# A change to a kernel

A Trainium2 kernel in raw Bass. Each change is traced through the code before it is run; then its result is given, and at the end why.

## The inputs

From the reference program:

~~~python
D_MODEL = 1024
BATCH = 1
SEQ = 512
DEPTH = 2
GRID_W = 64
EPS = 1e-6
ROPE_THETA = 10000.0
BLOCK = 128
A_HEADS = 4
A_DK = 128
A_DV = 128
A_CONV = 5
A_CHUNK = 64
A_CONV_CH = 2 * A_HEADS * A_DK + A_HEADS * A_DV
HD = 64
B_HEADS = 4
B_KV = 2
WINDOW = 128
C_HEADS = 4
C_KV = 2
PROJ_SIZES = (A_CONV_CH, A_HEADS * A_DV, 2 * A_HEADS, 2 * A_HEADS,
              B_HEADS * HD, B_KV * HD, B_KV * HD,
              C_HEADS * HD, C_KV * HD, C_KV * HD)
PROJ_DIM = 3088
MIX_WIDTH = A_HEADS * A_DV + B_HEADS * HD + C_HEADS * HD
N_EXPERTS = 16
CAP_FACTOR = 2
D_EXPERT = 1024
kernel_name = "hybrid_parallel_heads_ec_moe_encoder"
_drawn_inputs = setup_inputs
def setup_inputs(seed: int = 0) -> dict:
    key = jax.random.key(seed)
    ks = jax.random.split(key, 20)
    f32 = jnp.float32
    def nrm(k, shape, scale):
        return jax.random.normal(k, shape, f32) * scale
    x = nrm(ks[0], (BATCH, SEQ, D_MODEL), 1.0)
    norm1_g = 1.0 + nrm(ks[1], (DEPTH, D_MODEL), 0.02)
    w_in = nrm(ks[2], (DEPTH, D_MODEL, PROJ_DIM), D_MODEL ** -0.5)
    conv_w = nrm(ks[3], (DEPTH, A_CONV, A_CONV_CH), A_CONV ** -0.5)
    a_log = jnp.log(jax.random.uniform(ks[4], (DEPTH, 2, A_HEADS), f32, 1.0, 16.0))
    dt = jnp.exp(jax.random.uniform(ks[5], (DEPTH, 2, A_HEADS), f32, math.log(1e-3), math.log(1e-1)))
    dt_bias = dt + jnp.log(-jnp.expm1(-dt))
    a_norm_g = 1.0 + nrm(ks[6], (DEPTH, A_DV), 0.02)
    b_qnorm_g = 1.0 + nrm(ks[7], (DEPTH, HD), 0.02)
    b_knorm_g = 1.0 + nrm(ks[8], (DEPTH, HD), 0.02)
    b_sink = nrm(ks[9], (DEPTH, B_HEADS), 0.5)
    c_qnorm_g = 1.0 + nrm(ks[10], (DEPTH, HD), 0.02)
    c_knorm_g = 1.0 + nrm(ks[11], (DEPTH, HD), 0.02)
    w_out = nrm(ks[12], (DEPTH, MIX_WIDTH, D_MODEL), MIX_WIDTH ** -0.5)
    norm2_g = 1.0 + nrm(ks[13], (DEPTH, D_MODEL), 0.02)
    w_router = nrm(ks[14], (DEPTH, D_MODEL, N_EXPERTS), D_MODEL ** -0.5)
    w_gate = nrm(ks[15], (DEPTH, N_EXPERTS, D_MODEL, D_EXPERT), D_MODEL ** -0.5)
    w_up = nrm(ks[16], (DEPTH, N_EXPERTS, D_MODEL, D_EXPERT), D_MODEL ** -0.5)
    w_down = nrm(ks[17], (DEPTH, N_EXPERTS, D_EXPERT, D_MODEL), D_EXPERT ** -0.5)
    return {"x": x, "norm1_g": norm1_g, "w_in": w_in, "conv_w": conv_w,
            "a_log": a_log, "dt_bias": dt_bias, "a_norm_g": a_norm_g,
            "b_qnorm_g": b_qnorm_g, "b_knorm_g": b_knorm_g, "b_sink": b_sink,
            "c_qnorm_g": c_qnorm_g, "c_knorm_g": c_knorm_g, "w_out": w_out,
            "norm2_g": norm2_g, "w_router": w_router, "w_gate": w_gate,
            "w_up": w_up, "w_down": w_down}
def setup_inputs(seed=0):
    import zlib
    import numpy as np
    out = dict(_drawn_inputs(seed))
    spreads = {}
    factors = {'a_norm_g': 3.273,
     'b_qnorm_g': 8.0,
     'b_knorm_g': 8.0,
     'b_sink': 8.0,
     'c_qnorm_g': 8.0,
     'c_knorm_g': 8.0}
    for name, (base, spread) in spreads.items():
        noise = np.random.default_rng([zlib.crc32(name.encode()), seed]).standard_normal(out[name].shape)
        drawn = base * np.exp(spread * noise) if base else spread * noise
        out[name] = __import__('jax').numpy.asarray(drawn.astype(out[name].dtype))
    for name, factor in factors.items():
        out[name] = (out[name] * factor).astype(out[name].dtype)
    return out
~~~

## The kernel

This version passes the check below. Parts that the changes do not touch are left out, as marked.

~~~python
from contextlib import ExitStack
import numpy as np
import concourse.bass as bass
from concourse import mybir
ALU = mybir.AluOpType
ACT = mybir.ActivationFunctionType
F32 = mybir.dt.float32
F32R = mybir.dt.float32r
U32 = mybir.dt.uint32
AX = mybir.AxisListType.X
P = 128
EPS = 1e-6
LAYERS = 2
SEQ = 512
D = 1024
TT = SEQ // P
KD = D // P
HA = 4
NQKV = 3 * HA
PROJ = 3088
REST = PROJ - NQKV * P
HD = 64
HB = 4
NSLOT = 12
NE = 16
CAP = 2 * SEQ // NE
DE = 1024
Z0, BA0, AT0 = 0, 512, 528
VOFF = 384
GROUPS = 7
RW = REST // 4
PIECE = 2048
RAW_A = 3
SPLIT = 3
N_IN = 2 * GROUPS
N_OUT = 4
SCALE = HD ** -0.5
RAW_M = 6
PAIRS = NE // 2
PER = 12
TURN = 2 * PER
GATE, UP, DOWN = range(3)
STREAM = [(GATE, 0), (UP, 0), (GATE, 1), (DOWN, 0), (UP, 1), (DOWN, 1)]
POOL_SLOTS = (5,)
LOADS_A = (N_IN + N_OUT) // RAW_A
CONST_COLS = dict(ident=P, cum=2 * P, level=7 * P, window=3 * P, cos=2 * TT * HD, sin=2 * TT * HD,
                  iota=SEQ, tokid=TT)
def constants():
    p = np.arange(P)
    c = {"ident": np.eye(P)}
    c["cum"] = np.stack([p[:, None] <= p[None, :], p[:, None] >= p[None, :]], 1).reshape(P, -1)
    c["level"] = np.stack([(p[:, None] >> (l + 1) == p[None, :] >> (l + 1))
                           & (p[:, None] >> l != p[None, :] >> l) for l in range(7)], 1).reshape(P, -1)
# ... lines 54 to 58 left out
    def table(pos, dim):
        inv = f(10000.0) ** (-np.arange(0, dim, 2, dtype=f) / f(dim))
        ang = pos.astype(f)[:, None] * inv[None, :]
        sign = np.concatenate([-np.ones(dim // 2), np.ones(dim // 2)])
        ang = np.concatenate([ang, ang], -1)
        return np.cos(ang), np.sin(ang) * sign
# ... lines 65 to 72 left out
def const_at(name):
    at = 0
    for k, n in CONST_COLS.items():
        if k == name:
            return at, n
        at += n
ROW_COLS = dict(a_log=8, dt_bias=8, a_norm=P, gains=4 * HD, sink=HB)
ROWS = sum(ROW_COLS.values())
COLS = KD + NQKV * 5
def bc(ap, axis, shape):
    return ap.unsqueeze(axis).to_broadcast(shape)
def bass_hybrid_encoder(nc, x, rows, cols, norm2, w_in, w_out, w_router, w_gate, w_up, w_down, consts, out):
    ctx = ExitStack()
    with ctx:
        def sem(name):
            return ctx.enter_context(nc.semaphore(name))
        def sb(name, shape, dt=F32, at=None):
            return (at or ctx).enter_context(nc.sbuf_tensor(name, shape, dt))
        X = sb("X", [P, TT, D])
# ... lines 92 to 105 left out
        QT, KT = (sb(n, [P, HA, SEQ], at=one) for n in ("QT", "KT"))
        KN, VN_ = (sb(n, [P, TT, HA, P], at=one) for n in ("KN", "VA"))
        one.close()
        MH, ML = (sb(n, [P, KD, SEQ], F32R, at=mixer) for n in ("MH", "ML"))
        one = ExitStack()
        HH, HL = (sb(n, [P, KD, SEQ], F32R, at=one) for n in ("HH", "HL"))
        one.close()
        AQ = sb("AQ", [P, 6, SEQ], at=mixer)
        AW = sb("AW", [P, 3, 768], at=mixer)
        O = sb("O", [P, TT, HA, P], at=mixer)
        junk = sb("junk", [P, 2 * KD * SEQ - 6 * SEQ - 3 * 768 - TT * HA * P], at=mixer)[:, 0:512]
        one = ExitStack()
        XN = sb("XN", [P, TT, D], at=one)
        one.close()
        PR = sb("PR", [P, TT, REST], at=mixer)
        one = ExitStack()
        XP = sb("XP", [P, 2, SEQ + 4], at=one)
        VD = sb("VD", [P, HA, SEQ], at=one)
        one.close()
        OB = sb("OB", [P, TT, 2 * HB * HD], at=mixer)
        S = sb("S", [P, 2, HA, P], at=mixer)
# ... lines 127 to 132 left out
        GN = sb("GN", [P, NSLOT, HD], at=mixer)
# ... lines 134 to 136 left out
        EH, EL = (sb(n, [P, TT, D], F32R) for n in ("EH", "EL"))
        idx_rows = sb("idx_rows", [P, (NE + 2) * CAP])
        sel = sb("sel", [P, TT, 2 * CAP], F32R)
        XE = sb("XE", [P, KD, 2, P], F32R)
        selT = sb("selT", [P, SEQ])
        norm2_row = sb("norm2_row", [P, D])
        one = ExitStack()
        HT = sb("HT", [P, KD, SEQ], at=one)
        one.close()
        GU = sb("GU", [P, 2, DE])
        YT = sb("YT", [CAP, D])
        YE = sb("YE", [P, D])
# ... lines 149 to 151 left out
        SG = sb("SG", [P, DE // P, CAP])
        HM = sb("HM", [P, DE // P, CAP])
        HP = sb("HP", [P, DE // P, P], F32R)
        iota = sb("iota", [P, SEQ])
# ... lines 156 to 165 left out
        slot_gate = sb("slot_gate", [P, NE])
        gate_now = sb("gate_now", [P, 2])
        st2 = sb("st2", [P, 32])
        ps = ctx.enter_context(nc.psum_tensor("ps", [P, 8, 512], F32))
        used = [0]
        def small(*shape):
            n = int(np.prod(shape))
            v = st[:, used[0]:used[0] + n]
            used[0] += n
            if len(shape) == 2:
                return v.rearrange("p (a b) -> p a b", b=shape[1])
            if len(shape) == 3:
                return v.rearrange("p (a b c) -> p a b c", b=shape[1], c=shape[2])
            return v
# ... lines 180 to 219 left out
        oa_sq, oa_var, oa_std, z_exp, oa_done = (sem(n) for n in ("oa_sq", "oa_var", "oa_std", "z_exp", "oa_done"))
        mix_T, mix_hi, mix_lo, x_added = (sem(n) for n in ("mix_T", "mix_hi", "mix_lo", "x_added"))
        e_in, fold_set, e_sq, e_var, e_std, h_done, e_hi, e_lo, hT2_done, hT2_evac = (sem(n) for n in (
            "e_in", "fold_set", "e_sq", "e_var", "e_std", "h_done", "e_hi", "e_lo", "hT2_done", "hT2_evac"))
        logit_done, logit_max, logit_exp, aff_done, affT_done, chosen, chosen_T, spread_done, rows_done, top_ready = (sem(n) for n in (
            "logit_done", "logit_max", "logit_exp", "aff_done", "affT_done", "chosen", "chosen_T", "spread_done", "rows_done", "top_ready"))
        m_hi, m_lo, m_lo_pool, m_pass = (sem(n) for n in ("m_hi", "m_lo", "m_lo_pool", "m_pass"))
        sel_done, selT_done, gathered, xe_evac = (sem(n) for n in ("sel_done", "selT_done", "gathered", "xe_evac"))
        gu_evac, folded, sg_done, hm_done, hp_hi, hp_lo = (sem(n) for n in ("gu_evac", "folded", "sg_done", "hm_done", "hp_hi", "hp_lo"))
        yt_done, ye_done, scattered = (sem(n) for n in ("yt_done", "ye_done", "scattered"))
        slot_free = sem("slot_free")
        def piece_view(t, n):
            if n >= N_IN:
                return t[:, :].rearrange("p (k c) -> p k c", k=2)
            w = 512 if n < 2 * 3 else RW
            return t[:, 0:4 * w].rearrange("p (k c) -> p k c", k=4)
        def piece_dram(L, n):
            if n >= N_IN:
                m = n - N_IN
                return w_out[bass.ds(L, 1), m * 2 * P:(m + 1) * 2 * P, :].rearrange("l (k p) c -> p (l k) c", p=P)
            g, half = divmod(n, 2)
            c0, w = (g * 512, 512) if g < 3 else (NQKV * P + (g - 3) * RW, RW)
            return w_in[bass.ds(L, 1), half * 4 * P:(half + 1) * 4 * P, c0:c0 + w].rearrange("l (k p) c -> p (l k) c", p=P)
        UNITS = [(s, qt, h) for s in range(2) for qt in range(TT) for h in range(HB)]
        def key_tiles(s, qt):
            return range(max(0, qt - 1), min(TT, qt + 2)) if s == 0 else range(TT)
        def tile_of(d, t):
            return t if d == 0 else TT - 1 - t
        def win(u):
            return delta[u % 2]["DM"][:, :, :].rearrange("p a b -> p (a b)")
        def prob(u):
            return delta[u % 2]["NT"][:, :, :].rearrange("p a b -> p (a b)")
        def probT(u):
            return delta[u % 2]["NM"][:, :, :].rearrange("p a b -> p (a b)")
        def rounds(eng, n):
            eng.wait_ge(raw_full[n % RAW_A], 16 * (n // RAW_A + 1))
            if n >= SPLIT:
                m = n - SPLIT
                eng.wait_ge(passes, 4 * (m + 1) if m < N_IN else 4 * N_IN + 8 * (m - N_IN + 1))
            nc.scalar.activation(piece_view(whi[n % SPLIT], n), piece_view(raw[n % RAW_A], n), ACT.Copy).then_inc(hi_done, 1)
        def rests(eng, n):
            eng.wait_ge(hi_done, n + 1)
            nc.vector.tensor_tensor(piece_view(wlo[n % SPLIT], n), piece_view(raw[n % RAW_A], n),
                                    piece_view(whi[n % SPLIT], n), ALU.subtract).then_inc(lo_done, 1)
        def expert_dram(L, g, q):
            (m, e), j = STREAM[q // 4], q % 4
            w = (w_gate, w_up, w_down)[m]
            return w[bass.ds(L, 1), bass.ds(g * 2 + e, 1), j * 2 * P:(j + 1) * 2 * P, :].rearrange("l e (k p) c -> p (l e k) c", p=P)
        def two(t):
            return t[:, :].rearrange("p (k c) -> p k c", k=2)
        def by_pool(q):
            return q % RAW_M in POOL_SLOTS
        def dve_split(q):
            return sum(not by_pool(p) for p in range(q + 1))
        DVE_TURN, POOL_TURN = dve_split(TURN - 1), TURN - dve_split(TURN - 1)
        def wait_split(eng, g, q):
            if by_pool(q):
                eng.wait_ge(m_lo_pool, g * POOL_TURN + (q + 1 - dve_split(q)))
            else:
                eng.wait_ge(m_lo, g * DVE_TURN + dve_split(q))
        def expert_rounds(eng, g, q):
            slot = q % RAW_M
            eng.wait_ge(raw_full[slot], (g * (TURN // RAW_M) + (q // RAW_M + 1 + (LOADS_A if slot < RAW_A else 0))) * 16)
            eng.wait_ge(m_pass, g * TURN + (q + 1))
            nc.scalar.activation(whi[q % SPLIT][:, :], raw[slot][:, :], ACT.Copy).then_inc(m_hi, 1)
        def expert_rests(eng, g, q):
            eng.wait_ge(m_hi, g * TURN + (q + 1))
            o, a, b = wlo[q % SPLIT][:, :], raw[q % RAW_M][:, :], whi[q % SPLIT][:, :]
            if by_pool(q):
                nc.gpsimd.tensor_tensor(o, a, b, ALU.subtract).then_inc(m_lo_pool, 1)
            else:
                nc.vector.tensor_tensor(o, a, b, ALU.subtract).then_inc(m_lo, 1)
        with nc.Block() as block:
            @block.sync
            def _(sp):
                sp.dma_start(X[:, :, :], x.rearrange("o (t p) d -> p (o t) d", p=P)).then_inc(s_init, 16)
                a, n = const_at("ident")
                sp.dma_start(ident[:, :], consts[:, a:a + n]).then_inc(s_init, 16)
                sp.wait_ge(s_init, 32)
                sp.wait_ge(ones_set, 1)
            @block.gpsimd
            def _(pool):
                nc.gpsimd.memset(ones[:, :], 1.0).then_inc(ones_set, 1)
        with nc.Fori(0, LAYERS) as L:
            with nc.Block() as block:
                @block.sync
                def _(sp):
                    for n in range(2):
                        sp.dma_start(piece_view(raw[n], n), piece_dram(L, n)).then_inc(raw_full[n % RAW_A], 16)
                    sp.dma_start(row[:, :], rows[bass.ds(L, 1), :].to_broadcast([P, ROWS])).then_inc(par_in, 16)
                    sp.dma_start(col[:, :], cols[bass.ds(L, 1), :, :].rearrange("l p c -> p (l c)")).then_inc(par_in, 16)
                    for name, dst in (("cum", cum[:, :, :]), ("level", level[:, :, :]), ("window", window[:, :]),
                                      ("cos", cosT[:, :, :, :]), ("sin", sinT[:, :, :, :])):
                        a, n = const_at(name)
                        src = consts[:, a:a + n]
                        if name in ("cum", "level"):
                            src = src.rearrange("p (a b) -> p a b", b=P)
                        elif name != "window":
                            src = src.rearrange("p (a b c) -> p a b c", b=TT, c=HD)
                        sp.dma_start(dst, src).then_inc(const_in, 16)
                    for n in range(2, N_IN + N_OUT):
                        if n >= RAW_A:
                            sp.wait_ge(lo_done, n - RAW_A + 1)
                        sp.dma_start(piece_view(raw[n % RAW_A], n), piece_dram(L, n)).then_inc(raw_full[n % RAW_A], 16)
                    for i in range(RAW_A):
                        sp.wait_ge(lo_done, N_IN + N_OUT - RAW_A + i + 1)
                        sp.dma_start(two(raw[i]), expert_dram(L, 0, i)).then_inc(raw_full[i], 16)
                    sp.wait_ge(x_added, 8)
                    sp.dma_start(norm2_row[:, :], norm2[bass.ds(L, 1), :].to_broadcast([P, D])).then_inc(e_in, 16)
                    sp.dma_start(router[:, :, :], w_router[bass.ds(L, 1), :, :].rearrange("l (k p) e -> p (l k) e", p=P)).then_inc(e_in, 16)
                    for name, dst in (("iota", iota[:, :]), ("tokid", tokid[:, :])):
                        a, n = const_at(name)
                        sp.dma_start(dst, consts[:, a:a + n]).then_inc(e_in, 16)
                    for i in range(RAW_A, RAW_M):
                        sp.dma_start(two(raw[i]), expert_dram(L, 0, i)).then_inc(raw_full[i], 16)
                    def refill(g, q):
                        n = q + RAW_M
                        src = expert_dram(L, g + n // TURN, n % TURN)
                        wait_split(sp, g, q)
                        sp.sem_inc(slot_free, 1)
                        sp.dma_start(two(raw[q % RAW_M]), src).then_inc(raw_full[q % RAW_M], 16)
                    with sp.Fori(0, PAIRS - 1) as g:
                        for q in range(TURN):
                            refill(g, q)
                    for q in range(TURN - RAW_M):
                        refill(PAIRS - 1, q)
                @block.tensor
                def _(pe):
# ... lines 348 to 504 left out
                    def scores(u):
                        s, qt, h = UNITS[u]
                        kts = key_tiles(s, qt)
                        if u >= 2:
                            if s == 0 or UNITS[u - 2][0] == 0:
                                pe.wait_ge(win_done, min(u - 1, 16))
                            if UNITS[u - 2][0] == 1:
                                pe.wait_ge(prob_done, u - 1)
                        base = HD * (h // 2)
                        mm(ps[:, u % 2, 0:P * len(kts)], AQ[base:base + HD, 3 * s + h % 2, qt * P:(qt + 1) * P],
                           AQ[base:base + HD, 3 * s + 2, kts[0] * P:(kts[-1] + 1) * P], start=True, stop=True).then_inc(score_done, 1)
                    def transposed(u):
                        s, qt, h = UNITS[u]
                        pe.wait_ge(prob_done, u + 1)
                        if u >= 2:
                            pe.wait_ge(pT_evac, u - 1)
                        for j in range(len(key_tiles(s, qt))):
                            last = nc.tensor.transpose(ps[:, 2 + u % 2, j * P:(j + 1) * P], prob(u)[:, j * P:(j + 1) * P], ident[:, :])
                        last.then_inc(pT_done, 1)
                    def weighted(u):
                        s, qt, h = UNITS[u]
                        kts = key_tiles(s, qt)
                        pe.wait_ge(pT_evac, u + 1)
                        if u >= 8 and h == 0:
                            pe.wait_ge(ob_evac, u // 4 - 1)
                        for j, kt in enumerate(kts):
                            v = BA0 + 16 + s * 512 + VOFF + (h // 2) * HD
                            last = mm(ps[:, 4 + (u // 4) % 2, h * HD:(h + 1) * HD], probT(u)[:, j * P:(j + 1) * P],
                                      PR[:, kt, v:v + HD], start=j == 0, stop=j == len(kts) - 1)
                        last.then_inc(pv_done, 1)
# ... lines 535 to 563 left out
                    for t in range(TT):
                        pe.wait_ge(h_done, t + 1)
                        pe.wait_ge(x_added, 8)
                        if t >= 2:
                            pe.wait_ge(hT2_evac, 2 * (t - 1))
# ... lines 569 to 585 left out
                        last = nc.tensor.transpose(ps[:, 6, j * NE:(j + 1) * NE], twice[:, j, :, :].rearrange("p a b -> p (a b)"), ident[0:NE, 0:NE])
                    last.then_inc(chosen_T, 1)
                    pe.wait_ge(spread_done, 1)
                    for j in range(2):
                        last = mm(ps[:, j, :], ones[0:NE, :], spread[:, 8 * j:8 * j + 8, :].rearrange("p a b -> p (a b)"), start=True, stop=True)
                    last.then_inc(rows_done, 1)
                    pe.wait_ge(fold_set, 1)
                    pe.wait_ge(top_ready, 1)
                    pe.sem_inc(m_pass, SPLIT)
                    def gather():
                        for k in range(KD):
                            o = ps[:, k // 2, 256 * (k % 2):256 * (k % 2) + 256].rearrange("p (e z s) -> p e z s", e=2, z=2)
                            for z, part in enumerate((EH, EL)):
                                for t in range(TT):
                                    last = mm(o[:, :, z, :], part[:, t, k * P:(k + 1) * P], sel[:, t, :].rearrange("p (e s) -> p e s", e=2),
                                              start=t == 0, stop=t == TT - 1)
                            if k % 4 == 3:
                                last.then_inc(gathered, 1)
                    pe.wait_ge(sel_done, 1)
                    gather()
                    with pe.Fori(0, PAIRS) as g:
                        def times(block, js, bank, lhs):
                            for j in js:
                                q = 4 * block + j
                                wait_split(pe, g, q)
                                for kk in range(2):
                                    k = 2 * j + kk
                                    for half in range(2):
                                        for z, w in enumerate((whi, wlo)):
                                            last = mm(ps[:, bank + half, :], lhs(k), two(w[q % SPLIT])[:, kk, half * 512:(half + 1) * 512],
                                                      start=k == 0 and z == 0, stop=k == KD - 1 and z == 1)
                                last.then_inc(m_pass, 1)
                        def folds(j):
                            for f in range(DE // P):
                                last = mm(ps[:, 4 + j, f * CAP:(f + 1) * CAP], GU[:, j, f * P:(f + 1) * P], fold[:, :], start=True, stop=True)
                            last.then_inc(folded, 1)
                        def a(k):
                            return XE[:, k, 0, :]
                        def b(k):
                            return XE[:, k, 1, :]
                        def hidden(k):
                            return HP[:, k, :]
                        pe.wait_ge(xe_evac, g * 2 + 2)
                        pe.wait_ge(x_added, g * 8 + 8)
                        times(0, range(4), 0, a)
                        times(1, range(4), 2, a)
                        pe.wait_ge(gu_evac, g * 4 + 1)
                        times(2, range(2), 0, b)
                        pe.wait_ge(gu_evac, g * 4 + 2)
                        folds(0)
                        folds(1)
                        times(2, range(2, 4), 0, b)
                        pe.wait_ge(hp_lo, g * 2 + 1)
                        times(3, range(4), 6, hidden)
                        pe.wait_ge(gu_evac, g * 4 + 3)
                        folds(0)
                        times(4, range(4), 2, b)
                        pe.wait_ge(gu_evac, g * 4 + 4)
                        folds(1)
                        pe.wait_ge(sel_done, g + 2)
                        gather()
                        pe.wait_ge(hp_lo, g * 2 + 2)
                        pe.wait_ge(ye_done, g * 2 + 1)
                        times(5, range(4), 6, hidden)
                        pe.wait_ge(xe_evac, g * 2 + 4)
                        pe.wait_ge(selT_done, g + 1)
                        pe.wait_ge(ye_done, g * 2 + 2)
                        for n in range(8):
                            t, half = divmod(n, 2)
                            mm(ps[:, n, :], selT[:, t * P:(t + 1) * P], YE[:, half * 512:(half + 1) * 512], start=True, stop=True).then_inc(scattered, 1)
                @block.scalar
                def _(act):
                    A = nc.scalar.activation
                    for t in range(TT):
                        A(XN[:, t, :], X[:, t, :], ACT.Square, accum_out=ss1[:, t:t + 1]).then_inc(x_sq, 1)
                    rounds(act, 0)
                    rounds(act, 1)
                    act.wait_ge(x_var, 1)
                    A(rs1[:, :], ss1[:, :], ACT.Sqrt).then_inc(x_std, 1)
                    act.wait_ge(par_in, 32)
                    for k in range(KD):
                        act.wait_ge(xT_done, k + 1)
                        A(HH[:, k, :], ps[:, k, :], ACT.Copy, scale=g1[:, k:k + 1]).then_inc(hT_hi, 1)
                    def silu(ct):
                        dst = (QT, KT, VD)[ct // 4][:, ct % 4, :]
                        act.wait_ge(conv_done, ct + 1)
                        A(dst, dst, ACT.Silu).then_inc(silu_done, 1)
                    act.wait_ge(pad_set, 1)
                    for g in range(GROUPS):
# ... lines 675 to 677 left out
                        for t in range(4):
                            act.wait_ge(passes, 8 * g + 4 + t + 1)
                            b = 4 * (g % 2) + t
                            if g < 3:
                                ct = 4 * g + t
                                if ct >= 2:
                                    act.wait_ge(conv_done, ct - 1)
                                A(XP[:, ct % 2, 2:SEQ + 2], ps[:, b, :], ACT.Copy).then_inc(proj_evac, 1)
                                act.wait_ge(proj_evac, ct + 1)
                                A((QT, KT, VD)[g][:, t, :], XP[:, ct % 2, 0:SEQ], ACT.Copy, scale=cw[:, ct, 0:1]).then_inc(tap0, 1)
                                if ct >= 1:
                                    silu(ct - 1)
                            else:
                                if g == 3 and t == 0:
                                    silu(NQKV - 1)
                                A(PR[:, t, (g - 3) * RW:(g - 2) * RW], ps[:, b, 0:RW], ACT.Copy).then_inc(proj_evac, 1)
                    for i in range(12):
                        c, t = divmod(i, TT)
                        act.wait_ge(tok_T, i + 1)
                        dst = (O, KN, VN_)[c][:, t, :, :]
                        A(dst, ps[:, i % 8, :].rearrange("p (a b) -> p a b", b=P), ACT.Copy).then_inc(tok_evac, 1)
                        if c < 2:
                            if i >= 1:
# ... lines 701 to 704 left out
                    act.wait_ge(gate_z, 1)
                    A(eb[:, :, :], tb[:, :, :], ACT.Exp, scale=-1.0).then_inc(gate_e, 1)
                    A(beta[:, :, :], PR[:, :, BA0:BA0 + 8], ACT.Exp, scale=-1.0).then_inc(gate_e, 1)
                    A(ea[:, :], a_log, ACT.Exp).then_inc(gate_e, 1)
                    act.wait_ge(gate_w, 1)
                    A(lb[:, :, :], tb[:, :, :], ACT.Ln).then_inc(gate_ln, 1)
                    for i in range(8):
                        c, h = divmod(i, HA)
                        act.wait_ge(back_T, i + 1)
                        A((QT, KT)[c][:, h, :], ps[:, i, :], ACT.Copy).then_inc(back_evac, 1)
                    act.wait_ge(cum_diff, 1)
                    A(egc[:, :, :, :], gcc[:, :, :, :], ACT.Exp)
                    A(egl[:, :, :, :], gll[:, :, :, :], ACT.Exp)
                    A(kdc[:, :, :, :], kdc[:, :, :, :], ACT.Exp).then_inc(cum_exp, 1)
                    for t in range(TT):
# ... lines 720 to 728 left out
                        for d in range(2):
                            i = 2 * t + d
                            B, b0 = delta[d], 4 * d
                            act.wait_ge(t0_T, i + 1)
                            A(B["T"][:, :, :], ps[:, b0 + 3, :].rearrange("p (a b) -> p a b", b=P), ACT.Copy).then_inc(t0_evac, 1)
                        for l in range(1, 7):
                            for d in range(2):
# ... lines 736 to 738 left out
                                if c >= 2:
                                    act.wait_ge(y_done, c - 1)
                                A(B["XS"][:, :, :], ps[:, b0, :].rearrange("p (a b) -> p a b", b=P), ACT.Copy).then_inc(x_evac, 1)
                        for d in range(2):
                            i = 2 * t + d
                            B, b0 = delta[d], 4 * d
                            act.wait_ge(w_done, i + 1)
                            if t > 0:
                                act.wait_ge(v_done, i - 1)
                            A(B["WT"][:, :, :], ps[:, b0, :].rearrange("p (a b) -> p a b", b=P), ACT.Copy, scale=-1.0).then_inc(w_evac, 1)
                    act.wait_ge(oa_var, 1)
                    A(rsO[:, :, :], ssO[:, :, :], ACT.Sqrt).then_inc(oa_std, 1)
                    A(rsR[:, :, :], ssR[:, :, :], ACT.Sqrt).then_inc(r_std, 1)
                    A(PR[:, :, Z0:Z0 + 512], PR[:, :, Z0:Z0 + 512], ACT.Silu).then_inc(z_exp, 1)
                    for i in range(2 * TT):
                        t, half = divmod(i, 2)
                        act.wait_ge(aq_T, i + 1)
                        A(AQ[:, 3 * half:3 * half + 3, t * P:(t + 1) * P],
                          ps[:, 4 + 2 * (t % 2) + half, 0:3 * P].rearrange("p (a b) -> p a b", b=P), ACT.Copy).then_inc(aq_evac, 1)
                    act.wait_ge(aq_evac, 2 * TT)
                    for u, (s, qt, h) in enumerate(UNITS):
# ... lines 760 to 772 left out
                        if u >= 2:
                            act.wait_ge(pv_done, u - 1)
                        A(probT(u)[:, 0:n], ps[:, 2 + u % 2, 0:n], ACT.Copy).then_inc(pT_evac, 1)
                    act.wait_ge(pv_done, len(UNITS))
                    for m in range(SPLIT):
                        rounds(act, N_IN + m)
                    for k in range(KD):
                        act.wait_ge(mix_T, k + 1)
                        A(MH[:, k, :], ps[:, k, :], ACT.Copy).then_inc(mix_hi, 1)
                    rounds(act, N_IN + 3)
                    act.wait_ge(x_added, 8)
                    for t in range(TT):
                        A(GU[:, 0, :], X[:, t, :], ACT.Square, accum_out=st2[:, t:t + 1]).then_inc(e_sq, 1)
# ... lines 786 to 788 left out
                    for t in range(TT):
                        act.wait_ge(h_done, t + 1)
                        A(EH[:, t, :], hw[:, t % 2, :], ACT.Copy).then_inc(e_hi, 1)
                        for half in range(2):
                            act.wait_ge(hT2_done, 2 * t + half + 1)
                            A(HT[:, 4 * half:4 * half + 4, t * P:(t + 1) * P],
                              ps[:, 2 * (t % 2) + half, :].rearrange("p (a b) -> p a b", b=P), ACT.Copy).then_inc(hT2_evac, 1)
                    act.wait_ge(logit_max, 1)
                    A(aff[:, :, :], aff[:, :, :], ACT.Exp).then_inc(logit_exp, 1)
                    def tokens_in(i, part):
                        act.wait_ge(gathered, i * 2 + (part + 1))
                        A(XE[:, 4 * part:4 * part + 4, :, :].rearrange("p k e c -> p (k e c)"),
                          ps[:, 2 * part:2 * part + 2, :].rearrange("p a b -> p (a b)"), ACT.Copy).then_inc(xe_evac, 1)
                    tokens_in(0, 0)
                    tokens_in(0, 1)
                    with act.Fori(0, PAIRS) as g:
                        def rows_out(j, block):
                            act.wait_ge(m_pass, g * TURN + (SPLIT + 4 * block + 4))
                            A(GU[:, j, :], ps[:, 2 * j:2 * j + 2, :].rearrange("p a b -> p (a b)"), ACT.Copy).then_inc(gu_evac, 1)
                        def gate(n):
                            act.wait_ge(folded, g * 4 + (2 * n + 1))
                            A(SG[:, :, :], ps[:, 4, :].rearrange("p (a b) -> p a b", b=CAP), ACT.Silu).then_inc(sg_done, 1)
                        def hidden_hi(n):
                            act.wait_ge(hm_done, g * 2 + (n + 1))
                            A(HP[:, :, 0:CAP], HM[:, :, :], ACT.Copy).then_inc(hp_hi, 1)
                        def low_share(n, block):
                            act.wait_ge(m_pass, g * TURN + (SPLIT + 4 * block + 4))
                            A(YT[:, :], ps[CAP:P, 6:8, :].rearrange("p a b -> p (a b)"), ACT.Copy, scale=gate_now[CAP:P, n:n + 1]).then_inc(yt_done, 1)
                        after = {6: [lambda: rows_out(0, 0)], 10: [lambda: rows_out(1, 1)], 12: [lambda: gate(0)], 13: [lambda: hidden_hi(0)],
                                 14: [lambda: rows_out(0, 2)], 18: [lambda: low_share(0, 3)],
                                 22: [lambda: rows_out(1, 4), lambda: gate(1), lambda: tokens_in(g + 1, 0), lambda: hidden_hi(1), lambda: tokens_in(g + 1, 1)]}
                        for q in range(TURN):
                            expert_rounds(act, g, q)
                            for work_ in after.get(q, ()):
                                work_()
                        low_share(1, 5)
                @block.vector
                def _(dve):
                    V = nc.vector
                    chained = [0]
                    def step(ins):
                        chained[0] += 1
                        ins.then_inc(v_chain, 1)
                        dve.wait_ge(v_chain, chained[0])
                    dve.wait_ge(x_sq, TT)
                    V.tensor_scalar(ss1[:, :], ss1[:, :], 1.0 / D, EPS, ALU.mult, ALU.add).then_inc(x_var, 1)
                    dve.wait_ge(x_std, 1)
                    step(V.reciprocal(rs1[:, :], rs1[:, :]))
                    for t in range(TT):
                        V.tensor_scalar(XN[:, t, :], X[:, t, :], rs1[:, t:t + 1], None, ALU.mult).then_inc(x_normed, 1)
                    rests(dve, 0)
                    rests(dve, 1)
# ... lines 841 to 866 left out
                    dve.wait_ge(tok_ss, 8)
                    V.tensor_scalar(ssA[:, :, :, :], ssA[:, :, :, :], EPS, None, ALU.add).then_inc(qk_var, 1)
                    dve.wait_ge(qk_std, 1)
                    step(V.reciprocal(rsA[:, :, :, :], rsA[:, :, :, :]))
# ... lines 871 to 882 left out
                    V.reciprocal(beta[:, :, :], beta[:, :, :])
                    V.tensor_scalar(tb[:, :, :], eb[:, :, :], 1.0, None, ALU.add).then_inc(gate_w, 1)
                    dve.wait_ge(gate_w, 1)
                    step(V.scalar_tensor_tensor(eb[:, :, :], tb[:, :, :], -1.0, eb[:, :, :], ALU.add, ALU.subtract))
# ... lines 887 to 974 left out
                    def qk(t):
                        return PR[:, t, AT0:AT0 + 1024].rearrange("p (s c) -> p s c", s=2)[:, :, 0:VOFF].rearrange("p s (a b) -> p s a b", b=HD)
# ... lines 977 to 1010 left out
                    for u, (s, qt, h) in enumerate(UNITS):
# ... lines 1012 to 1018 left out
                        if s == 0:
                            off = (kts[0] - qt + 1) * P
                            V.tensor_tensor(win(u)[:, 0:n], src, window[:, off:off + n], ALU.add).then_inc(win_done, 1)
                            dve.wait_ge(win_done, u + 1)
                            src = win(u)[:, 0:n]
# ... lines 1024 to 1026 left out
                        if s == 0 and h == HB - 1:
                            dve.wait_ge(max_done, u + 1)
                            V.tensor_tensor(esk[:, r, :], nmx[:, r, :], sink, ALU.add).then_inc(sink_in, 1)
                        if u % 4 == 1 and u > 4:
                            finish(u // 4 - 1)
# ... lines 1032 to 1038 left out
                    for b in range(8):
                        t, half = divmod(b, 2)
                        dve.wait_ge(passes, 4 * N_IN + 8 * (N_OUT - 1) + b + 1)
                        xs = X[:, t, half * 512:(half + 1) * 512]
                        V.tensor_tensor(xs, xs, ps[:, b, :], ALU.add).then_inc(x_added, 1)
                    dve.wait_ge(e_sq, TT)
                    V.tensor_scalar(st2[:, 0:4], st2[:, 0:4], 1.0 / D, EPS, ALU.mult, ALU.add).then_inc(e_var, 1)
                    dve.wait_ge(e_in, 64)
                    dve.wait_ge(e_std, 1)
# ... lines 1048 to 1072 left out
                    V.tensor_copy(twice[:, 0, 1, :], twice[:, 0, 0, :])
                    V.tensor_copy(twice[:, 1, :, :], bc(best[:, :], 1, [NE, 2, CAP])).then_inc(chosen, 1)
                    V.tensor_tensor(spread[:, :, :], bc(twice[:, 0, 0, :], 1, [NE, NE, CAP]), bc(ident[0:NE, 0:NE], 2, [NE, NE, CAP]), ALU.mult).then_inc(spread_done, 1)
                    dve.wait_ge(chosen_T, 1)
                    pair = ps[:, 6, 0:NE].rearrange("p (g e) -> p g e", e=2)
# ... lines 1078 to 1080 left out
                    dve.wait_ge(rows_done, 1)
                    V.tensor_copy(idx_rows[:, NE * CAP:], ps[:, 0, 0:2 * CAP])
                    V.tensor_copy(idx_rows[:, 0:NE * CAP], ps[:, 0:2, :].rearrange("p a b -> p (a b)")).then_inc(top_ready, 1)
                    dve.wait_ge(top_ready, 1)
                    def choose(columns):
                        for t in range(TT):
                            last = V.tensor_scalar(sel[:, t, :], idx_rows[:, columns], tokid[:, t:t + 1], None, ALU.is_equal)
                        last.then_inc(sel_done, 1)
                    choose(slice(0, 2 * CAP))
                    with dve.Fori(0, PAIRS) as g:
                        def hidden(n):
                            dve.wait_ge(sg_done, g * 2 + (n + 1))
                            dve.wait_ge(folded, g * 4 + (2 * n + 2))
                            V.tensor_tensor(HM[:, :, :], SG[:, :, :], ps[:, 5, :].rearrange("p (a b) -> p a b", b=CAP), ALU.mult).then_inc(hm_done, 1)
                        def hidden_lo(n):
                            dve.wait_ge(hp_hi, g * 2 + (n + 1))
                            V.tensor_tensor(HP[:, :, CAP:P], HM[:, :, :], HP[:, :, 0:CAP], ALU.subtract).then_inc(hp_lo, 1)
                        def output(n):
                            dve.wait_ge(yt_done, g * 2 + (n + 1))
                            V.scalar_tensor_tensor(YE[n * CAP:(n + 1) * CAP, :], ps[0:CAP, 6:8, :].rearrange("p a b -> p (a b)"),
                                                   gate_now[0:CAP, n:n + 1], YT[:, :], ALU.mult, ALU.add).then_inc(ye_done, 1)
                        def next_choice():
                            dve.wait_ge(gathered, g * 2 + 2)
                            choose(bass.ds(g * P + P, P))
                        def tokens_of_slots():
                            V.tensor_scalar(selT[:, :], iota[:, :], slot_tok[:, bass.ds(g, 1)], None, ALU.is_equal).then_inc(selT_done, 1)
                        V.tensor_copy(gate_now[:, :], slot_gate[:, bass.ds(g * 2, 2)])
                        after = {2: [tokens_of_slots], 8: [next_choice], 12: [lambda: hidden(0)], 13: [lambda: hidden_lo(0)],
                                 18: [lambda: output(0)], 22: [lambda: hidden(1), lambda: hidden_lo(1)]}
                        for q in range(TURN):
                            if not by_pool(q):
                                expert_rests(dve, g, q)
                            for work_ in after.get(q, ()):
                                work_()
                        output(1)
                        for n in range(8):
                            t, half = divmod(n, 2)
                            dve.wait_ge(scattered, g * 8 + (n + 1))
                            xs = X[:, t, half * 512:(half + 1) * 512]
                            V.tensor_tensor(xs, xs, ps[:, n, :], ALU.add).then_inc(x_added, 1)
                @block.gpsimd
                def _(pool):
                    G = nc.gpsimd
                    chained = [0]
                    def step(ins):
                        chained[0] += 1
                        ins.then_inc(p_chain, 1)
                        pool.wait_ge(p_chain, chained[0])
                    G.memset(XP[:, :, 0:2], 0.0)
# ... lines 1130 to 1142 left out
                    for t in range(TT):
                        for d in range(2):
                            i = 2 * t + d
                            B = delta[d]
# ... lines 1147 to 1150 left out
                        for d in range(2):
                            i = 2 * t + d
                            tl = tile_of(d, t)
                            B = delta[d]
# ... lines 1155 to 1158 left out
                        for l in range(7):
                            for d in range(2):
                                i = 2 * t + d
                                B = delta[d]
# ... lines 1163 to 1170 left out
                            if l == 1:
                                for d in range(2):
                                    i = 2 * t + d
                                    tl = tile_of(d, t)
                                    B = delta[d]
# ... lines 1176 to 1228 left out
            def _(sp):
                sp.dma_start(out.rearrange("o (t p) d -> p (o t) d", p=P), X[:, :, :]).then_inc(s_out, 16)
                sp.wait_ge(s_out, 16)
_INS = ["x", "rows", "cols", "norm2", "w_in", "w_out", "w_router", "w_gate", "w_up", "w_down", "consts"]
_OUTS = [((1, SEQ, D), "float32")]
def kernel(**inputs):
# ... lines 1235 to 1248 left out
    for name in _INS:
        a = _np.ascontiguousarray(laid[name])
        arrays[f"in_{name}_dram"] = a
        args.append(nc.dram_tensor(f"in_{name}_dram", a.shape, _mybir.dt.from_np(a.dtype), kind="ExternalInput").ap())
    for n, (shape, dtype) in enumerate(_OUTS):
        args.append(nc.dram_tensor(f"out_{n}_dram", shape, _mybir.dt.from_np(_np.dtype(dtype)), kind="ExternalOutput").ap())
# ... lines 1255 to 1258 left out
~~~

## The check

Each version is built for the chip and then run in the instruction-level simulator with its race detector on. The run must end, and the outputs must be finite and agree with the reference within bounds. A version can fail by a data race, a semaphore race, a deadlock, NaN or inf, wrong values, a read of memory that it has not written, or a refusal by the build. The simulator fills memory that was never written with NaN and refuses most reads of bytes that still belong to an earlier tile.

## Change 1, to the kernel above

~~~diff
--- before.py
+++ after.py
@@ -41,7 +41,7 @@
 TURN = 2 * PER
 GATE, UP, DOWN = range(3)
 STREAM = [(GATE, 0), (UP, 0), (GATE, 1), (DOWN, 0), (UP, 1), (DOWN, 1)]
-POOL_SLOTS = (5,)
+BY_POOL = (3, 9, 15, 21)
 LOADS_A = (N_IN + N_OUT) // RAW_A
 CONST_COLS = dict(ident=P, cum=2 * P, level=7 * P, window=3 * P, cos=2 * TT * HD, sin=2 * TT * HD,
                   iota=SEQ, tokid=TT)
@@ -226,7 +226,7 @@
         m_hi, m_lo, m_lo_pool, m_pass = (sem(n) for n in ("m_hi", "m_lo", "m_lo_pool", "m_pass"))
         sel_done, selT_done, gathered, xe_evac = (sem(n) for n in ("sel_done", "selT_done", "gathered", "xe_evac"))
         gu_evac, folded, sg_done, hm_done, hp_hi, hp_lo = (sem(n) for n in ("gu_evac", "folded", "sg_done", "hm_done", "hp_hi", "hp_lo"))
-        yt_done, ye_done, scattered = (sem(n) for n in ("yt_done", "ye_done", "scattered"))
+        yt_done, ye_done, zeroed, scattered = (sem(n) for n in ("yt_done", "ye_done", "zeroed", "scattered"))
         slot_free = sem("slot_free")
         def piece_view(t, n):
             if n >= N_IN:
@@ -268,7 +268,7 @@
         def two(t):
             return t[:, :].rearrange("p (k c) -> p k c", k=2)
         def by_pool(q):
-            return q % RAW_M in POOL_SLOTS
+            return q in BY_POOL
         def dve_split(q):
             return sum(not by_pool(p) for p in range(q + 1))
         DVE_TURN, POOL_TURN = dve_split(TURN - 1), TURN - dve_split(TURN - 1)
@@ -592,6 +592,10 @@
                     pe.wait_ge(fold_set, 1)
                     pe.wait_ge(top_ready, 1)
                     pe.sem_inc(m_pass, SPLIT)
+                    pe.wait_ge(selT_done, 1)
+                    pe.wait_ge(ye_done, 1)
+                    for half in range(2):
+                        mm(ps[:, 6 + half, :], selT[:, 0:P], YE[:, 0:512], start=True, stop=True).then_inc(zeroed, 1)
                     def gather():
                         for k in range(KD):
                             o = ps[:, k // 2, 256 * (k % 2):256 * (k % 2) + 256].rearrange("p (e z s) -> p e z s", e=2, z=2)
@@ -601,6 +605,10 @@
                                               start=t == 0, stop=t == TT - 1)
                             if k % 4 == 3:
                                 last.then_inc(gathered, 1)
+                    def scatter(ns):
+                        for n in ns:
+                            t, half = divmod(n, 2)
+                            mm(ps[:, 4 + n % 4, :], selT[:, t * P:(t + 1) * P], YE[:, half * 512:(half + 1) * 512], start=True, stop=True).then_inc(scattered, 1)
                     pe.wait_ge(sel_done, 1)
                     gather()
                     with pe.Fori(0, PAIRS) as g:
@@ -626,12 +634,19 @@
                         def hidden(k):
                             return HP[:, k, :]
                         pe.wait_ge(xe_evac, g * 2 + 2)
-                        pe.wait_ge(x_added, g * 8 + 8)
-                        times(0, range(4), 0, a)
-                        times(1, range(4), 2, a)
+                        times(0, range(3), 0, a)
+                        pe.wait_ge(ye_done, g * 2 + 2)
+                        pe.wait_ge(selT_done, g + 1)
+                        scatter(range(4))
+                        times(0, range(3, 4), 0, a)
+                        times(1, range(3), 2, a)
+                        pe.wait_ge(x_added, g * 8 + 12)
+                        scatter(range(4, 8))
+                        times(1, range(3, 4), 2, a)
                         pe.wait_ge(gu_evac, g * 4 + 1)
                         times(2, range(2), 0, b)
                         pe.wait_ge(gu_evac, g * 4 + 2)
+                        pe.wait_ge(x_added, g * 8 + 16)
                         folds(0)
                         folds(1)
                         times(2, range(2, 4), 0, b)
@@ -645,14 +660,13 @@
                         pe.wait_ge(sel_done, g + 2)
                         gather()
                         pe.wait_ge(hp_lo, g * 2 + 2)
-                        pe.wait_ge(ye_done, g * 2 + 1)
+                        pe.wait_ge(ye_done, g * 2 + 3)
                         times(5, range(4), 6, hidden)
-                        pe.wait_ge(xe_evac, g * 2 + 4)
-                        pe.wait_ge(selT_done, g + 1)
-                        pe.wait_ge(ye_done, g * 2 + 2)
-                        for n in range(8):
-                            t, half = divmod(n, 2)
-                            mm(ps[:, n, :], selT[:, t * P:(t + 1) * P], YE[:, half * 512:(half + 1) * 512], start=True, stop=True).then_inc(scattered, 1)
+                    pe.wait_ge(ye_done, PAIRS * 2 + 2)
+                    pe.wait_ge(selT_done, PAIRS + 1)
+                    scatter(range(4))
+                    pe.wait_ge(x_added, PAIRS * 8 + 12)
+                    scatter(range(4, 8))
                 @block.scalar
                 def _(act):
                     A = nc.scalar.activation
@@ -801,6 +815,7 @@
                           ps[:, 2 * part:2 * part + 2, :].rearrange("p a b -> p (a b)"), ACT.Copy).then_inc(xe_evac, 1)
                     tokens_in(0, 0)
                     tokens_in(0, 1)
+                    act.wait_ge(zeroed, 2)
                     with act.Fori(0, PAIRS) as g:
                         def rows_out(j, block):
                             act.wait_ge(m_pass, g * TURN + (SPLIT + 4 * block + 4))
@@ -811,17 +826,18 @@
                         def hidden_hi(n):
                             act.wait_ge(hm_done, g * 2 + (n + 1))
                             A(HP[:, :, 0:CAP], HM[:, :, :], ACT.Copy).then_inc(hp_hi, 1)
-                        def low_share(n, block):
-                            act.wait_ge(m_pass, g * TURN + (SPLIT + 4 * block + 4))
+                        def low_share(n, passed):
+                            act.wait_ge(m_pass, g * TURN + (SPLIT + passed))
                             A(YT[:, :], ps[CAP:P, 6:8, :].rearrange("p a b -> p (a b)"), ACT.Copy, scale=gate_now[CAP:P, n:n + 1]).then_inc(yt_done, 1)
-                        after = {6: [lambda: rows_out(0, 0)], 10: [lambda: rows_out(1, 1)], 12: [lambda: gate(0)], 13: [lambda: hidden_hi(0)],
-                                 14: [lambda: rows_out(0, 2)], 18: [lambda: low_share(0, 3)],
+                        after = {1: [lambda: low_share(1, 0)], 6: [lambda: rows_out(0, 0)], 10: [lambda: rows_out(1, 1)], 12: [lambda: gate(0)], 13: [lambda: hidden_hi(0)],
+                                 14: [lambda: rows_out(0, 2)], 18: [lambda: low_share(0, 16)],
                                  22: [lambda: rows_out(1, 4), lambda: gate(1), lambda: tokens_in(g + 1, 0), lambda: hidden_hi(1), lambda: tokens_in(g + 1, 1)]}
                         for q in range(TURN):
                             expert_rounds(act, g, q)
                             for work_ in after.get(q, ()):
                                 work_()
-                        low_share(1, 5)
+                    act.wait_ge(m_pass, PAIRS * TURN + SPLIT)
+                    A(YT[:, :], ps[CAP:P, 6:8, :].rearrange("p a b -> p (a b)"), ACT.Copy, scale=gate_now[CAP:P, 1:2]).then_inc(yt_done, 1)
                 @block.vector
                 def _(dve):
                     V = nc.vector
@@ -1087,6 +1103,17 @@
                             last = V.tensor_scalar(sel[:, t, :], idx_rows[:, columns], tokid[:, t:t + 1], None, ALU.is_equal)
                         last.then_inc(sel_done, 1)
                     choose(slice(0, 2 * CAP))
+                    V.tensor_copy(gate_now[:, :], slot_gate[:, 0:2])
+                    V.tensor_scalar(selT[:, :], iota[:, :], -1.0, None, ALU.is_equal).then_inc(selT_done, 1)
+                    for half in range(2):
+                        last = V.tensor_scalar(YE[:, half * 512:(half + 1) * 512], iota[:, :], -1.0, None, ALU.is_equal)
+                    last.then_inc(ye_done, 1)
+                    def to_tokens(g, ns):
+                        for n in ns:
+                            t, half = divmod(n, 2)
+                            dve.wait_ge(scattered, g * 8 + (n + 1))
+                            xs = X[:, t, half * 512:(half + 1) * 512]
+                            V.tensor_tensor(xs, xs, ps[:, 4 + n % 4, :], ALU.add).then_inc(x_added, 1)
                     with dve.Fori(0, PAIRS) as g:
                         def hidden(n):
                             dve.wait_ge(sg_done, g * 2 + (n + 1))
@@ -1096,7 +1123,7 @@
                             dve.wait_ge(hp_hi, g * 2 + (n + 1))
                             V.tensor_tensor(HP[:, :, CAP:P], HM[:, :, :], HP[:, :, 0:CAP], ALU.subtract).then_inc(hp_lo, 1)
                         def output(n):
-                            dve.wait_ge(yt_done, g * 2 + (n + 1))
+                            dve.wait_ge(yt_done, g * 2 + (2 - n))
                             V.scalar_tensor_tensor(YE[n * CAP:(n + 1) * CAP, :], ps[0:CAP, 6:8, :].rearrange("p a b -> p (a b)"),
                                                    gate_now[0:CAP, n:n + 1], YT[:, :], ALU.mult, ALU.add).then_inc(ye_done, 1)
                         def next_choice():
@@ -1104,20 +1131,21 @@
                             choose(bass.ds(g * P + P, P))
                         def tokens_of_slots():
                             V.tensor_scalar(selT[:, :], iota[:, :], slot_tok[:, bass.ds(g, 1)], None, ALU.is_equal).then_inc(selT_done, 1)
-                        V.tensor_copy(gate_now[:, :], slot_gate[:, bass.ds(g * 2, 2)])
-                        after = {2: [tokens_of_slots], 8: [next_choice], 12: [lambda: hidden(0)], 13: [lambda: hidden_lo(0)],
+                        def last_pair():
+                            output(1)
+                            V.tensor_copy(gate_now[:, :], slot_gate[:, bass.ds(g * 2, 2)])
+                        after = {1: [last_pair], 4: [lambda: to_tokens(g, (0, 1))], 5: [lambda: to_tokens(g, (2, 3))],
+                                 8: [lambda: to_tokens(g, (4, 5))], 9: [lambda: to_tokens(g, (6, 7)), tokens_of_slots], 14: [next_choice], 12: [lambda: hidden(0)], 13: [lambda: hidden_lo(0)],
                                  18: [lambda: output(0)], 22: [lambda: hidden(1), lambda: hidden_lo(1)]}
                         for q in range(TURN):
                             if not by_pool(q):
                                 expert_rests(dve, g, q)
                             for work_ in after.get(q, ()):
                                 work_()
-                        output(1)
-                        for n in range(8):
-                            t, half = divmod(n, 2)
-                            dve.wait_ge(scattered, g * 8 + (n + 1))
-                            xs = X[:, t, half * 512:(half + 1) * 512]
-                            V.tensor_tensor(xs, xs, ps[:, n, :], ALU.add).then_inc(x_added, 1)
+                    dve.wait_ge(yt_done, PAIRS * 2 + 1)
+                    V.scalar_tensor_tensor(YE[CAP:P, :], ps[0:CAP, 6:8, :].rearrange("p a b -> p (a b)"),
+                                           gate_now[0:CAP, 1:2], YT[:, :], ALU.mult, ALU.add).then_inc(ye_done, 1)
+                    to_tokens(PAIRS, range(8))
                 @block.gpsimd
                 def _(pool):
                     G = nc.gpsimd
~~~

### Trace

1. The hunks in order.
 - `BY_POOL = (3, 9, 15, 21)` replaces `POOL_SLOTS`, and `by_pool` tests membership.
 - New semaphore `zeroed`.
 - PE prologue: waits on `selT_done`, `ye_done`; two matmuls into banks 6 and 7.
 - New `scatter(ns)` into banks 4 to 7.
 - PE loop: the previous pair is scattered inside blocks 0 and 1; the `x_added` waits move; `times(5)` waits `ye_done` 2g+3; the tail is rewritten.
 - ACT: `zeroed` wait; `low_share(1, 0)` at q=1; `low_share(0, 16)`; tail copy to `YT`.
 - DVE: initial `gate_now`, `selT`, `YE`; `to_tokens`; `output` waits 2g+(2-n); `last_pair`; moved `next_choice` and `tokens_of_slots`; tail.

2. Split counts. `dve_split` and `wait_split` derive from `by_pool`. DVE_TURN=20 and POOL_TURN=4, as before. For q=3, `q + 1 - dve_split(q)` = 4-3 = 1; for q=21 it is 22-18 = 4; for q=23 the DVE count is 20. Pool now writes `wlo[0]` instead of `wlo[2]`. Is that slot free? `expert_rounds` waits `m_pass` 24g+q+1, which is piece q-3 passed, and the rest waits `m_hi`. The Pool operands are all SBUF. The Pool loop itself is left out; whether it calls `by_pool` is not visible.

3. `ye_done`. Before the loop: 1. In trip g, `output(1)` gives 2g+2 and `output(0)` gives 2g+3. PE waits 2g+2 before `scatter(range(4))` and 2g+3 before `times(5)`. g=0: 2, 3; g=3: 8, 9; g=7: 16, 17; tail 18 = `PAIRS * 2 + 2`. `yt_done`: 2g+1 from `low_share(1, 0)`, 2g+2 from `low_share(0, 16)`; `output(1)` waits 2g+1, `output(0)` 2g+2, tail 17. The reversed `2 - n` matches the new order.

4. `selT_done`, `scattered`, `x_added`. `selT_done` is 1 before the loop and g+2 after `tokens_of_slots`; PE waits g+1, tail 9. `scattered` gains 8 per trip; `to_tokens` waits 8g+n+1, tail 64+n+1. `x_added` starts at 8: after n=3 it is 8g+12, after n=7 8g+16, exactly PE's waits. Tail: 72 on entry, 76 = `PAIRS * 8 + 12` after four.

5. First trip contents. Can NaN enter? `V.tensor_scalar(selT, iota, -1.0, is_equal)` writes 512 zeros per partition, and both halves of `YE` become zero the same way; `iota` arrived under `e_in` 64. The matmul uses `selT[:, 0:P]`, so M=128 and all partitions of banks 6 and 7 are written with `start=True`. ACT waits `zeroed` 2 before `low_share(1, 0)` reads `ps[CAP:P, 6:8, :]`. `gate_now` was copied earlier on DVE than the op raising `ye_done`, and DVE is strict FIFO. Thus `YT`, `YE` and the first scatter are zeros.

6. Do the earlier `YE` and `YT` writes touch live bytes? `HT` is 4096 words and covers exactly `GU` (2048), `YT` and `YE`. Its matmul use ends before the logits, which precede `chosen` and `top_ready` on DVE. `selT` is not in that region. Banks 6 and 7: the `pair` read of bank 6 precedes `top_ready`, which PE waits for.

7. Bank by bank in the loop.
 - Banks 0 to 3: PE no longer scatters there, so the lost start wait `x_added` 8g+8 and `xe_evac` 2g+4 guarded nothing further; the next trip's `xe_evac` wait 2(g+1)+2 is that same value, before `times(0)`.
 - Banks 4, 5: the last readers, `gate(1)` and `hidden(1)`, precede `hp_lo` 2g+2, waited for before `times(5)`. Folds come after `x_added` 8g+16.
 - Banks 6, 7: `low_share(1, 0)` needs `m_pass` 24g+3, all passes of the previous trip. `output(1)` follows, and PE waits for its `ye_done`. `times(3)` follows `x_added` 8g+16. The Trainium skill's PSUM page says two engines on one bank and quadrant collide; between scatter n and n+4 into one bank lies `x_added` 8g+12.

8. Single-buffer reuse. `YE` rows 64 to 127 are rewritten in trip g+1, after `to_tokens` of trip g saw `scattered` 8g+8; rows 0 to 63 at q=18, also after it. `selT` is rewritten after `to_tokens(g, (6, 7))`. `YT`: `low_share(1, 0)` is behind `times(5)`, which waited for `output(0)`; `low_share(0, 16)` is behind pass 15, PE having waited for `output(1)`. `sel`: `next_choice` at q=14 waits `gathered` 2g+2, and PE's next gather waits `sel_done` g+2.

9. `gate_now` is overwritten directly after `output(1)` reads it. ACT's read is finished because `output(1)` waited for `yt_done`. The DVE write-after-read: the Trainium skill's VectorE page has the next op start only when the pipeline empties, though warning that this does not protect a read after write; an op that is not held starts earlier. Here both are on one FIFO engine and the copy writes after the scalar operand was taken. The later reader `output(0)` waits `yt_done` 2g+2, reached through `hp_lo`, raised by later DVE work, so read after write is ordered by semaphores. Values: `output(1)` uses pair g-1, `output(0)` pair g, tail pair 7.

10. Deadlock, trip g. DVE q=1 blocks on ACT q=1, which needs only the earlier passes. PE runs pieces 0 to 2 (DVE q=2 follows `last_pair`), then scatters 0 to 3. DVE does piece 4 before `to_tokens` (0,1) and piece 5 before (2,3). PE needs 4, 5, 6 and then `x_added` 8g+12: DVE has reached it before piece 6. PE scatters 4 to 7 before piece 7; DVE reads them after piece 8, whose rounding needs pass 5 only. PE then takes pieces 8 and 9 and waits 8g+16, met by DVE at q=9 without needing piece 10 (`after` runs for Pool's q too). ACT q=10 `rows_out(1, 1)` needs pass 7, met. At q=22 ACT needs pass 19, and `times(5)` needs `output(0)` from q=18. The cycle never closes; trip 7 and the tail run the same way, the tail needing `m_pass` 195.

11. Layer 1 needs every counter, `zeroed` included, to start from zero. The lines that reset semaphores between layers are left out, so whether the new name is covered cannot be settled. If not, ACT would pass `zeroed` early in layer 1.

12. Weighing. Scatter of pair g-1 combines `selT` of pair g-1, `YE` rows from `output(0)` of trip g-1 and `output(1)` of trip g: the right pair. The riskiest new access is the scatter into banks 6 and 7 beside `low_share(1, 0)` and `output(1)`, closed by `pe.wait_ge(ye_done, g * 2 + 2)`. No printed line fails; residual doubt lies in the unseen reset and Pool loop. Forecast: it passes.

Verdict before the run: it passes the check (chance of passing: 83 in 100).

### Result

The version failed with a data race.

~~~text
RaceCondition: Single-core race (core 0)
WRITE(gate_now) without proper synchronization with prior op READ(gate_now) which is DVE instruction #492, but this WRITE is only synchronized with DVE instructions through #489.
Prior Instruction I-5650 : DVE TensorScalarPtr wait:S[yt_done]>=R[DVE_tmp_5647] out=[dt.float32@YE_set+65536:[[1024, 64], [1, 1024]]] in=[dt.float32@ps_set+3072:[[4096, 64], [1, 1024]], dt.float32@gate_now_set+1:[[2, 64], [1, 1]], dt.float32@YT_set:[[1024, 64], [1, 1024]]] op0=AluOpType.mult reverse0=False op1=AluOpType.add reverse1=False apply_transpose=False is_tensor_scalar_addr=False is_scalar_tensor_tensor=True is_tensor_tensor_scan=False negate_second_output=False  update:S[ye_done]++1
Current Instruction I-5651 : DVE TensorCopy out=[dt.float32@gate_now_set:[[2, 128], [1, 2]]] in=[dt.float32@slot_gate_set:R[DVE_tmp_5654][[16, 128], [1, 2]]] 
~~~

## Trying a fix

Step 9 looked at exactly this pair and wrongly trusted the FIFO: I-5650 is `output(1)` reading `gate_now`, with update `ye_done`; I-5651 is the `tensor_copy` added in `last_pair`, ordered only through DVE #489, short of read #492. The repair must wait for `ye_done` 2g+2 between them.

~~~diff
--- before.py
+++ after.py
@@ -1134,4 +1134,5 @@
                         def last_pair():
                             output(1)
+                            dve.wait_ge(ye_done, g * 2 + 2)
                             V.tensor_copy(gate_now[:, :], slot_gate[:, bass.ds(g * 2, 2)])
                         after = {1: [last_pair], 4: [lambda: to_tokens(g, (0, 1))], 5: [lambda: to_tokens(g, (2, 3))],
~~~

`ye_done` is 1 before the loop and gains two per trip, `output(1)` first, so 2g+2 means that this read has completed. Only DVE raises it, and the awaited increment is already issued, so no cycle of waits arises. The preloop copy and the last `output(1)` have no such close overwrite. What remains is a fault hidden behind this one, in the left-out Pool loop or the reset of `zeroed`; the other printed reuses of `YE`, `YT`, `selT` and the banks are ordered. Chance of passing: 87 in 100.

The patched version passed the check.

The run confirms that the one wait removes the race and closes no cycle of waits; the patched version was not run on a chip. It cures the reported fault with a real wait for the reader's completion. The wait stands in DVE's queue, so the DVE work behind the copy also comes after `output(1)`. By the `held()` model used below, a chip would order this pair even without the wait, so what the run shows is that the order which the check asks for is now stated by a semaphore. The patch keeps every part of the change. The printed code shows no second place to mend.

## Why change 1 failed

The rule that decides comes from the message: the checker does not take DVE queue order as completion of an earlier read.

The old kernel copied `gate_now` at the top of the trip. Between the previous `output(1)` and that copy stood eight `dve.wait_ge(scattered, ...)`, and PE scattered only after `pe.wait_ge(ye_done, g * 2 + 2)`. The change moved those waits away.

On a chip (not run), the Trainium skill's VectorE model points to no harm: the read's output starts in quadrant 2 and the copy's in quadrant 0, so `held()` holds the copy until earlier Vector instructions finish.

The trace in hindsight. Step 9 found the exact pair and closed it wrongly: "Here both are on one FIFO engine and the copy writes after the scalar operand was taken." No line was quoted that waits for `output(1)` to complete. The step even noted that an op that is not held starts earlier, and did not test `held()`.

The printed code gave two signs. The diff removed the `scattered` waits between read and copy without a replacement at this place. The kernel also waits on DVE's own semaphores elsewhere: `step`, `dve.wait_ge(win_done, u + 1)`, `dve.wait_ge(top_ready, 1)`.

The wait on `yt_done` in `output(1)` covers ACT's read of `gate_now`, as step 9 said, but not DVE's own. Step 12 then ranked the PSUM scatter as riskiest, and its "No printed line fails" is false for the same pair. Step 11's doubt about `zeroed` caused no failure in the patched version. The recounts in steps 2, 3, 4 and 10 hold.

To carry over. When a raw Bass change moves an overwrite directly behind a read of the same buffer on one engine, look for a wait or an explicit drain that the overwrite stands behind and that implies the read has completed, such as a wait on the reader's own semaphore or a chain of waits on other engines, since this checker does not accept DVE queue order alone; list which waits formerly lay between the two.
